# A change to a kernel

A Trainium2 kernel in raw Bass. Each change is traced through the code before it is run; then its result is given, and at the end why.

## The inputs

From the reference program:

~~~python
D_MODEL = 1024
BATCH = 1
SEQ = 512
DEPTH = 1
CHUNK = 64
Q_BLOCK = 128
EPS = 1e-6
DIFF_HEADS = 8
DIFF_DH = 64
DIFF_W = DIFF_HEADS * 2 * DIFF_DH
CH_HEADS = 8
CH_DH = 64
CH_W = CH_HEADS * CH_DH
CH_LEFT = 8
REL_CLIP = 128
PEER_HEADS = 8
PEER_NKEYS = 128
PEER_NEXP = PEER_NKEYS * PEER_NKEYS
PEER_DKEY = 128
PEER_TOPK = 16
PEER_BLOCK = 128
IN_SIZES = (DIFF_W, DIFF_W, DIFF_W, CH_W, CH_W, CH_W, D_MODEL, D_MODEL)
IN_COLS = sum(IN_SIZES)
IN_SPLITS = tuple(int(s) for s in np.cumsum(IN_SIZES)[:-1])
DEPTH_2 = 2
N_META = 16
N_MIXERS = 3
LEAD_PAD = (-N_META) % CHUNK
RMS_EPS = 1e-6
D_FF = 4 * D_MODEL
GDN_QK_HEADS = 8
GDN_V_HEADS = 16
GDN_HEAD_DIM = 128
GDN_CONV = 4
GDN_QK_DIM = GDN_QK_HEADS * GDN_HEAD_DIM
GDN_V_DIM = GDN_V_HEADS * GDN_HEAD_DIM
GDN_CONV_DIM = 2 * GDN_QK_DIM + GDN_V_DIM
GDN_IN = GDN_CONV_DIM + GDN_V_DIM + 2 * GDN_V_HEADS
MLSTM_HEADS = 8
MLSTM_QK_DIM = D_MODEL // 2
MLSTM_V_DIM = D_MODEL
MLSTM_DQK = MLSTM_QK_DIM // MLSTM_HEADS
def setup_inputs(seed=0):
    out = dict(first_inputs(seed))
    for name, value in second_inputs(seed + 1).items():
        if name != "x":
            out[name + "_2"] = value
    return out
def setup_inputs(seed=0):
    import zlib
    import numpy as np
    out = dict(_drawn_inputs(seed))
    spreads = {}
    factors = {'b_gate': 8.0,
     'diff_lk1': 2.774,
     'diff_lq2': 2.903,
     'diff_subln_w': 4.244,
     'chunk_rel_bias': 6.502,
     'norm2_w': 8.0,
     'peer_u': 2.943,
     'gdn_norm_2': 4.399,
     'mlstm_norm_2': 27.931,
     'ffn_norm_2': 3.299}
    for name, (base, spread) in spreads.items():
        noise = np.random.default_rng([zlib.crc32(name.encode()), seed]).standard_normal(out[name].shape)
        drawn = base * np.exp(spread * noise) if base else spread * noise
        out[name] = jnp.asarray(drawn.astype(out[name].dtype))
    for name, factor in factors.items():
        out[name] = (out[name] * factor).astype(out[name].dtype)
    return out
~~~

## The kernel

This version passes the check below. Parts that the changes do not touch are left out, as marked.

~~~python
from contextlib import ExitStack
import math
import numpy as np
import concourse.bass as bass
from concourse import mybir
ALU = mybir.AluOpType
ACT = mybir.ActivationFunctionType
F32 = mybir.dt.float32
F32R = mybir.dt.float32r
U32 = mybir.dt.uint32
AX = mybir.AxisListType.X
NEG = -1.0e30
# ... lines 13 to 22 left out
SHARED = dict(
    mdec="dec", mqk="kk", mvt="vtr", mkt="ktr", mo="so", msn="sn", if_mm="ba_mm", mdup_mm="dup_mm",
    mcum="cum", mdd="dd", mw="attn", mke="ke", mst="st", mog="og", mlp="lpd", mnum="r",
    mdup="dup", ml_exp="dec_exp", ml_in="gdn_in", mec="ec", mdd_exp="dd_exp", mbv="vd", mn="vn", mden="o",
# ... lines 27 to 32 stand in the diff
    def __init__(self, nc, ctx):
        self.nc, self.ctx = nc, ctx
# ... lines 35 to 40 left out
    def count(self, name, key, by, engine):
        sem = SHARED.get(name, name)
        assert self.giver.setdefault(sem, engine) == engine, (name, key, engine, self.giver[sem])
        assert (name, key) not in self.value, (name, key)
        self.total[sem] = self.total.get(sem, 0) + by
        self.value[name, key] = self.total[sem]
class Issued:
    def __init__(self, engine, ins, by):
        self.engine, self.ins, self.by = engine, ins, by
    def then_inc(self, name, *key):
        s = self.engine.signals
        if self.ins is None:
            s.count(name, key, self.by, self.engine.name)
        else:
            self.ins.then_inc(s.sem(name), self.by)
class Engine:
# ... lines 57 to 59 left out
    def wait_ge(self, name, *key):
        if self.q is None:
            return
        v = self.signals.value[name, key]
        sem = SHARED.get(name, name)
        if v > self.seen.get(sem, 0):
            self.q.wait_ge(self.signals.sem(sem), v)
            self.seen[sem] = v
    def mm(self, out, l, r, start=True, stop=True):
        return Issued(self, self.q and self.q.matmul(out, l, r, start=start, stop=stop), 1)
    def tr(self, out, in_, ident):
        return Issued(self, self.q and self.q.transpose(out, in_, ident), 1)
    def act(self, out, in_, func, bias=None, scale=1.0, accum=None):
        if self.q is None:
            return Issued(self, None, 1)
        kw = dict(scale=scale)
        if bias is not None:
            kw["bias"] = bias
        if accum is not None:
            kw["accum_out"] = accum
        if func in (ACT.Exp, ACT.Ln):
            if self.table != EXP_AND_LN:
                self.nc.add_instruction(mybir.InstLoadActFuncSet(
                    act_func_set_id=EXP_AND_LN, name=self.nc.get_next_instruction_name(),
                    engine=mybir.EngineType.Activation))
            self.table = EXP_AND_LN
        elif func in (ACT.Silu, ACT.Gelu, ACT.Sigmoid, ACT.Tanh):
            self.table = None
        return Issued(self, self.q.activation(out, in_, func, **kw), 1)
    def copy(self, out, in_):
        return self.act(out, in_, ACT.Copy)
    def tt(self, out, a, b, op):
        return Issued(self, self.q and self.q.tensor_tensor(out, a, b, op), 1)
# ... lines 93 to 98 left out
    def stt(self, out, a, s, b, op0, op1):
        return Issued(self, self.q and self.q.scalar_tensor_tensor(
            out=out, in0=a, scalar=s, in1=b, op0=op0, op1=op1), 1)
# ... lines 102 to 106 left out
        return Issued(self, self.q and self.q.tensor_reduce(out=out, in_=in_, op=op, axis=AX), 1)
# ... lines 108 to 111 left out
    def match_replace(self, out, vals, in_):
        return Issued(self, self.q and self.q.match_replace(
            out=out, in_to_replace=vals, in_values=in_, imm_value=-3.0e38), 1)
    def scan(self, out, a, b):
# ... lines 116 to 121 stand in the diff
        return Issued(self, self.q and self.q.scalar_tensor_tensor(
            out=out, in0=a, scalar=1.0, in1=b, op0=ALU.mult, op1=ALU.mult, accum_out=total), 1)
    def gather(self, out, rows, in_):
        return Issued(self, self.q and self.q.indirect_dma_start(
            out, None, in_, bass.IndirectOffsetOnAxis(ap=rows, axis=0)), 16)
    def dma(self, out, in_):
        return Issued(self, self.q and self.q.dma_start(out, in_), 16)
class Ring:
    def __init__(self, bufs, last=None, given=()):
        self.bufs, self.at, self.slot, self.before = bufs, {}, {}, {}
        self.free = [(j, tuple(given)) for j in range(len(bufs))]
        self.last = last
    def can(self, below=99):
        return any(j < below for j, _ in self.free)
    def take(self, key, below=99):
        assert self.can(below), ("no buffer has been given back", key)
        assert key not in self.at, key
        n = next(n for n, (j, _) in enumerate(self.free) if j < below)
        j, given = self.free.pop(n)
        self.at[key], self.slot[key], self.before[key] = self.bufs[j], j, given
        if self.last is not None:
            self.before[key] = self.last.get(self.bufs[j], ())
        return self.bufs[j]
    def give(self, key, *given):
        j = self.slot[key]
        self.free.append((j, given))
        if self.last is not None:
            self.last[self.bufs[j]] = given
def clear(engine, ring, key):
    for signal in ring.before[key]:
        engine.wait_ge(*signal)
    return ring.at[key]
def weave(main, side):
    for k in side:
        for _ in range(k):
            next(main, None)
    for _ in main:
# ... lines 159 to 162 left out
        live.sort(key=lambda s: (s[0] / s[3], s[1]))
# ... lines 164 to 231 left out
CONST_SMALL = ["ident", "mask", "lev0", "lev1", "lev2", "lev3", "lev4", "lev5", "iota"]
# ... lines 233 to 237 left out
        self.pieces = pieces
# ... lines 239 to 245 stand in the diff
        base_at = (nc.sbuf_base + 63) // 64 * 64
        NCOL = (nc.sbuf_usable_end - base_at) // 4 - 64
        ctx.enter_context(nc.sbuf_tensor("slab", [128, NCOL + 16], F32))
        PS = [ctx.enter_context(nc.psum_tensor(f"bank{i}", [128, 512], F32))[:, :] for i in range(8)]
        top = [0]
        n_alloc = [0]
        def alloc(name, *dims, dt=F32):
            n = int(np.prod(dims))
            o = top[0]
            top[0] += n
            assert top[0] <= NCOL, (name, top[0], NCOL)
            n_alloc[0] += 1
            a = nc.alloc_sbuf_tensor_at(f"{name}_{n_alloc[0]}", [128, n], dt, offset=base_at + 4 * o,
                                        align_bytes=4)[:, :]
            if len(dims) == 2:
                return a.rearrange("p (a b) -> p a b", a=dims[0])
            if len(dims) == 3:
                return a.rearrange("p (a b c) -> p a b c", a=dims[0], b=dims[1])
            return a
# ... lines 265 to 267 left out
        def do(kind, *args):
            ORDER.append((kind, args))
# ... lines 270 to 283 left out
        def send():
# ... lines 285 to 350 left out
        CST = alloc("cst", 9, 128)
        CS = {n: CST[:, i, :] for i, n in enumerate(CONST_SMALL)}
        CB_ = alloc("cols", 210)
        ROWP = alloc("rows", 8)
        IDENT = CS["ident"]
# ... lines 356 to 362 left out
        SQ = Ring([alloc("sq", 512) for _ in range(2)])
# ... lines 364 to 370 left out
        PA = banks(3, 4, 5, 6, 7)
# ... lines 372 to 374 left out
        def rms(key, ring, parts, n, scale, needs=()):
# ... lines 376 to 715 left out
        ROW_STEPS = []
# ... lines 717 to 720 left out
        def used(n):
            kind, k = ROW_STEPS[n]
            return ("dot", k) if kind == "u" else ("rsum", k)
        def rows(first, last):
# ... lines 725 to 729 left out
            for n in range(first, last):
# ... lines 731 to 733 left out
                kind, k = ROW_STEPS[n]
# ... lines 735 to 948 left out
        def three(ap, g):
            return ap[:, 3 * g:3 * g + 3, :]
        def b3(c128):
            return c128.unsqueeze(1).to_broadcast([128, 3, 128])
        def four(ap, g):
            return three(ap, g).rearrange("p c (h i) -> p c h i", h=2)
        def ps3(ps):
            return ps[:, 0:384].rearrange("p (c x) -> p c x", c=3)
# ... lines 957 to 961 left out
        RB = alloc("rb", 9, 64)[0:16]
        CUM = alloc("cum", 9, 64)[0:16]
        BC = alloc("bc", 9, 8)
        NBE = alloc("nbe", 9, 8)
# ... lines 966 to 973 stand in the diff
        XC = Ring([alloc("xc", 532) for _ in range(1)])
# ... lines 975 to 978 left out
        KD2 = alloc("xr", 9, 128)
        XR = Ring([three(KD2, g) for g in range(3)])
        RO = Ring([alloc("ro", 384) for _ in range(2)])
        BB, TA = alloc("bb", 9, 128), alloc("ta", 9, 128)
        work = top[0]
        RR = [alloc("rr", 9, 64)[0:16] for _ in range(3)]
        DUP = Ring([alloc("dup", 9, 2, 64)[0:16] for _ in range(2)])
        RST = alloc("rst", 576)[0:16]
        NA = alloc("na", 2)
        end = top[0]
# ... lines 989 to 994 stand in the diff
        def gates_gdn():
            do("gdn_load")
            do("gdn_zero")
            yield 1
            for n in range(2):
                for hf in range(2):
                    PA.take(("ba", n, hf))
                    PA.give(("ba", n, hf), ("ba", n, hf))
                    do("ba", n, hf)
                    yield 1
# ... lines 1005 to 1010 stand in the diff
                PA.take(("dup", n))
                do("gdn_dup", n)
                DUP.give(n, ("dup_mm", n))
# ... lines 1014 to 1019 stand in the diff
            def step():
# ... lines 1021 to 1107 left out
                    sums_part("ffn0", *x)
                OX.give(p, ("dense", g))
# ... lines 1110 to 1146 stand in the diff
                    PA.take(("x", p, lv, g))
                    XR.take((p, lv, g))
                    do("level_x", p, lv, g)
# ... lines 1150 to 1158 stand in the diff
                    XR.give((p, lv, g), ("tmm", p, lv, g))
                    yield 1
# ... lines 1161 to 1194 left out
        def scan_gdn(p):
            ST.take(p)
            for c in range(9):
# ... lines 1198 to 1214 left out
                PA.give(("so", p, c), ("o", p, c))
                if c < 8:
                    for d in range(2):
# ... lines 1218 to 1229 stand in the diff
            if 0 <= t - 3 < 8:
# ... lines 1231 to 1233 left out
        for t in range(11):
            streams = [(dense_gdn(t), 64 * (t < 8) + 32 * (2 <= t < 10) + 32 * (t > 2))]
# ... lines 1236 to 1242 stand in the diff
        ffn(0)
# ... lines 1244 to 1264 left out
        gates_done = (("mdup", 2, 1),)
# ... lines 1266 to 1440 left out
        for t in range(6):
            streams = [(dense_ml(t), 64 * (t < 4) + 32 * (1 <= t < 5) + 32 * (t > 1))]
# ... lines 1443 to 1450 left out
        def program(e, steps):
            for kind, args in ORDER:
                if kind in steps:
                    steps[kind](*args)
        def scratch_of(g):
            return scratch[g]
        def row_bcast(pe, row, h0, g, ps):
            v = ps[:, 0:384].rearrange("p (c h i) -> p c h i", c=3, h=2)
            nh = row.shape[0]
            for d in range(2):
                i = pe.mm(v[:, :, d, :], IDENT[0:nh, h0 + d:h0 + d + 1].to_broadcast([nh, 128]),
                          row[:, 3 * g:3 * g + 3, :])
            return i
        def cols_of(src, lv, o):
            b = 1 << lv
            return src.rearrange("p (m r) -> p m r", r=2 * b)[:, :, o:o + b]
        def pe_program(pe):
# ... lines 1468 to 1570 left out
            def onehot(tb, q8):
# ... lines 1572 to 1574 left out
                for q in range(2):
# ... lines 1576 to 1578 left out
                    i.then_inc("ohmm", tb, q8, q)
            def ba(n, hf):
# ... lines 1581 to 1590 left out
            def gdn_dup(n):
                ps = PS[clear(pe, PA, ("dup", n))]
                pe.wait_ge("dupx", n, 1)
                d = DUP.at[n].rearrange("p c d i -> p c (d i)")
# ... lines 1595 to 1619 stand in the diff
                    i = pe.tr(ps[:, n * 128:(n + 1) * 128], flat_pair(VD.at[p])[:, 3 * g + n, :], IDENT)
                i.then_inc("vtr", p, g)
            def keys_out(p, g):
                ps = PS[clear(pe, PA, ("ke", p, g))]
# ... lines 1624 to 1635 stand in the diff
                if lv == 1:
                    pe.wait_ge("ta0", p, g)
                else:
                    pe.wait_ge("ta", p, lv - 1, g)
                for n in range(3):
                    i = pe.mm(ps[:, n * 128:(n + 1) * 128], BB[:, 3 * g + n, :], TA[:, 3 * g + n, :])
                i.then_inc("xmm", p, lv, g)
# ... lines 1643 to 1662 stand in the diff
                for d in range(2):
                    i = pe.mm(ps[d * 64:d * 64 + 64, 0:128], KS.at[p][:, c, :], ST.at[p][:, d, :])
                i.then_inc("ksm", p, c)
            def scan_v(p, c):
# ... lines 1667 to 1669 left out
                else:
                    pe.wait_ge("bv", p, 0)
                pe.wait_ge("tb", p, 5, c // 3)
                pe.mm(ps[:, 0:128], TB.at[p][:, c, :],
                      RC.at[p, c] if c else flat_pair(VD.at[p])[:, 0, :]).then_inc("vnm", p, c)
            def scan_s(p, c):
# ... lines 1676 to 1678 left out
                pe.wait_ge("attn", p, c // 3)
                i = pe.mm(po[:, 0:128], vn, DD.at[p][:, c, :], True, c == 0)
                if c:
                    pe.wait_ge("qe", p, c // 3)
# ... lines 1683 to 1731 left out
            def ml_state(p, c):
# ... lines 1733 to 1737 left out
                pe.mm(ps[:, 128:256], KE1.at[p][:, c, :], ONES).then_inc("msn", p, c)
            def ml_scan(p, c):
# ... lines 1740 to 1746 left out
                bv, dd, ec = BV1.at[p][:, c, :], DD1.at[p][:, c, :], EC1.at[p][:, c, :]
                for x, o in ((bv, 0), (ONES, 128)):
                    i = pe.mm(ps[:, o:o + 128], x, dd, True, c == 0)
                    if c:
                        i = pe.mm(ps[:, o:o + 128], ST1.at[p, c][:, o:o + 128], ec, False, True)
                i.then_inc("mo", p, c)
            program(pe, dict(
# ... lines 1754 to 1760 stand in the diff
            def fence(i):
# ... lines 1762 to 1767 left out
            def split(n):
# ... lines 1769 to 1773 left out
                for k in range(0, 8, s.parts):
                    dv.wait_ge("w_hi", n, k)
                    dv.tt(lo[:, k:k + s.parts, :], raw[:, k:k + s.parts, :], hi[:, k:k + s.parts, :].bitcast(F32),
                          ALU.subtract).then_inc("w_lo_dv", n, k)
# ... lines 1778 to 2013 left out
            def gdn_exp():
                dv.wait_ge("dup", 0, 1)
                dv.wait_ge("dec_exp", 2)
                dv.stt(NBE, NBE, -1.0, BC, ALU.mult, ALU.mult).then_inc("nbe", 0)
            def conv(p, n):
# ... lines 2019 to 2022 left out
                dv.ts(yc, xc[:, 3:531], col("conv", 4 * blk + 3), None, ALU.mult).then_inc("conv", p, n, 3)
                for s in (2, 1, 0):
                    dv.wait_ge("conv", p, n, s + 1)
                    dv.stt(yc, xc[:, s:s + 528], col("conv", 4 * blk + s), yc, ALU.mult, ALU.add).then_inc(
                        "conv", p, n, s)
            def l2(p, n):
# ... lines 2029 to 2031 left out
                dv.wait_ge("rinv", "l2", p, n, 1)
                dv.wait_ge("gz", 16)
                dv.stt(dst[:, 0, 48:64], yc[:, 0:16], sc, r[:, 0:16], ALU.mult, ALU.mult).then_inc("qk", p, n, 0)
# ... lines 2035 to 2067 stand in the diff
            def level_x(p, lv, g):
                x = clear(dv, XR, (p, lv, g))
                dv.wait_ge("xmm", p, lv, g)
# ... lines 2071 to 2087 stand in the diff
                dv.wait_ge("bv", p, c // 3)
                dv.stt(rc, PS[PA.at["ks", p, c]][:, 0:128], NBE[:, c, p:p + 1], flat_pair(VD.at[p])[:, c, :],
                       ALU.mult, ALU.add).then_inc("r", p, c)
            def scan_s(p, c):
# ... lines 2092 to 2096 left out
                for d in range(2):
# ... lines 2098 to 2101 left out
                    else:
                        dv.stt(st[:, d, :], st[:, d, :], LB[:, c, 2 * p + d:2 * p + d + 1], ps,
                               ALU.mult, ALU.add).then_inc("st", p, c, d)
            def gdn_gate(p, g):
# ... lines 2106 to 2111 left out
            def gdn_split(p, e):
# ... lines 2113 to 2140 left out
            def ml_decay(p, g):
                dd = clear(dv, DD1, p)
# ... lines 2143 to 2147 left out
            def ml_pairs(p, g):
                dd, ke = DD1.at[p], clear(dv, KE1, p)
# ... lines 2150 to 2165 left out
            def ml_div(p, g):
# ... lines 2167 to 2170 left out
                dv.recip(three(den, g), three(den, g)).then_inc("mdv", p, g, 1)
                dv.wait_ge("mdv", p, g, 1)
                dv.tt(three(v2, g), three(v2, g), three(den, g), ALU.mult).then_inc("mnum", p, g)
# ... lines 2174 to 2180 left out
            def ml_split(p, e):
                oh, ol = OX1.at[p]
                dv.wait_ge("mogh", p, e)
                dv.tt(ol[:, e, :], ZM.at[p][:, e, 48:576], oh[:, e, :].bitcast(F32), ALU.subtract).then_inc(
                    "mogl", p, e)
            program(dv, dict(
                fence=fence, constants=constants, split=split, norm=norm, resid=resid, lam=lam, scores=scores,
                weigh=weigh, att_split=att_split, gated=gated, merge=merge, top16=top16, pairs=pairs, picked=picked,
# ... lines 2189 to 2196 stand in the diff
        def ac_program(ac):
# ... lines 2198 to 2201 left out
            def constants():
                ac.dma(CB_, X["cols"][:, :]).then_inc("const", 0)
                ac.dma(ROWP[0:16, 0:4], X["rows"][:, :]).then_inc("const", 1)
                ac.dma(CST, X["cst"].rearrange("p (a b) -> p a b", a=9)).then_inc("const", 2)
                ac.dma(H[:, :, 0:16], X["meta"].rearrange("p (k t) -> p k t", k=8)).then_inc("meta", 0)
                ac.wait_ge("ones", 1)
            def split(n):
# ... lines 2209 to 2211 left out
                ac.wait_ge(f"raw{RAWR.slot[n]}", n)
                for k in range(0, 8, s.parts):
                    ac.copy(hi[:, k:k + s.parts, :], raw[:, k:k + s.parts, :]).then_inc("w_hi", n, k)
# ... lines 2215 to 2248 left out
            def x_load():
# ... lines 2250 to 2380 left out
            def ba(n, hf):
# ... lines 2382 to 2401 left out
            def gdn_dup(n):
                ac.wait_ge("dup_mm", n)
                to_cols(PS[PA.at["dup", n]], 16, (BC, CC, LC, None)[n], LB if n == 3 else None, "dup", n)
            def gdn_exp():
# ... lines 2406 to 2409 left out
            def gdn_take(p, n, hf):
# ... lines 2411 to 2414 left out
                if n < 4:
                    xc = clear(ac, XC, (p, n))
                    ac.wait_ge("dense", g)
                    ac.copy(xc[:, 3 + a:3 + b], ps).then_inc("gdn_in", p, n, hf)
# ... lines 2419 to 2422 left out
            def conv_v(p, n):
                vb, yc = clear(ac, VD, p), YC.at[p, n]
                ac.wait_ge("conv", p, n, 0)
# ... lines 2426 to 2428 left out
            def conv_qk(p, n):
                yc = YC.at[p, n]
# ... lines 2431 to 2447 stand in the diff
                ac.copy(vn, PS[PA.at["vn", p, c]][:, 0:128]).then_inc("vn", p, c)
            def gdn_split(p, e):
                oh, _ = clear(ac, OX, p)
                ac.wait_ge("og", p, 2, 1)
                ac.copy(oh[:, e, :], ZG.at[p][:, e, 48:576]).then_inc("ogh", p, e)
            def scan_s(p, c):
                ac.wait_ge("so", p, c)
                ac.copy(flat_pair(VD.at[p])[:, c, :], PS[PA.at["so", p, c]][:, 0:128]).then_inc("o", p, c)
            def gw_load():
                ac.dma(GWT, X["w_if"].rearrange("p (k f) -> p k f", k=8)).then_inc("if_w", 0)
            def ml_load():
                ac.dma(RST1, X["reset"][0:8, :]).then_inc("mrst", 0)
            def gw_split():
                ac.wait_ge("if_w", 0)
                ac.copy(GWH, GWT).then_inc("gwh", 0)
# ... lines 2463 to 2500 left out
            def ml_decay(p, g):
                ec = clear(ac, EC1, p)
                ac.wait_ge("mdec", p, g)
                ac.act(three(ec, g), ps3(PS[PA.at["mdec", p, g]]), ACT.Exp).then_inc("mec", p, g)
            def ml_pairs(p, g):
                dd, bv = DD1.at[p], clear(ac, BV1, p)
                ac.wait_ge("mddm", p, g)
                ac.act(three(dd, g), three(dd, g), ACT.Exp).then_inc("mdd_exp", p, g)
                ac.wait_ge("mvt", p, g)
                ac.copy(three(bv, g), ps3(PS[PA.at["mvt", p, g]])).then_inc("mbv", p, g)
            def ml_scan(p, c):
# ... lines 2512 to 2514 left out
                ac.copy(flat_pair(VD1.at[p])[:, c, :], ps[:, 0:128]).then_inc("mn", p, c)
                ac.act(den[:, c, :], ps[:, 128:256], ACT.Abs).then_inc("mden", p, c)
            def ml_split(p, e):
                oh, _ = clear(ac, OX1, p)
                ac.wait_ge("mog", p, 2, 1)
                ac.copy(oh[:, e, :], ZM.at[p][:, e, 48:576]).then_inc("mogh", p, e)
            program(ac, dict(
                fence=fence, constants=constants, split=split, rms_sum=rms_sum, rms_squares=rms_squares, rms_part=rms_part, rms_inv=rms_inv, norm=norm, x_load=x_load, meta_in=meta_in, lam=lam, att_copy=att_copy,
                att_vt=att_vt, exps=exps, transp=transp, att_out=att_out, att_split=att_split, gate=gate,
# ... lines 2524 to 2531 stand in the diff
            def fence(i):
# ... lines 2533 to 2539 left out
            def split(n):
# ... lines 2541 to 2545 left out
                for k in range(0, 8, s.parts):
                    po.wait_ge("w_hi", n, k)
                    po.tt(lo[:, k:k + s.parts, :], raw[:, k:k + s.parts, :], hi[:, k:k + s.parts, :].bitcast(F32),
                          ALU.subtract).then_inc("w_lo_po", n, k)
# ... lines 2550 to 2556 left out
            def row(n):
                kind, k = ROW_STEPS[n]
# ... lines 2559 to 2567 left out
            def gdn_dup(n):
# ... lines 2569 to 2576 left out
                po.wait_ge("ba", 0, 1)
                if n:
                    po.wait_ge("cum", 0)
                for x in range(2):
                    po.tcopy(d[:, :, x, :], (RB, CUM, RR[0], RR[2])[n]).then_inc("dupx", n, x)
            def gdn_zero():
# ... lines 2583 to 2589 left out
            def keys_twice(p):
                if p:
                    po.wait_ge("tmm", p - 1, 5, 2)
                po.wait_ge("qk", p, 1, 1)
# ... lines 2594 to 2609 stand in the diff
                po.wait_ge("m", p, 0, g)
                po.tt(three(tb, g), b3(IDENT), three(tb, g), ALU.subtract).then_inc("tb0", p, g)
            def times_z(key):
# ... lines 2613 to 2644 left out
            def ml_decay(p, g):
                q2, dd, ec = flat_pair(QD1.at[p]), DD1.at[p], EC1.at[p]
                po.wait_ge("mdd", p, g, 0)
                po.tt(three(dd, g), three(dd, g), b3(CS["mask"]), ALU.add).then_inc("mddm", p, g)
                po.wait_ge("mec", p, g)
                po.wait_ge("ml_in", p, 0, 1, 1)
# ... lines 2651 to 2657 stand in the diff
                s = SLABS[n]
                buf = clear(sp, RAWR, n)
                sp.dma(buf, X[s.name][s.i]).then_inc(f"raw{RAWR.slot[n]}", n)
            def g_load(g):
                gj = clear(sp, GJ, g)
                for signal in g_done:
                    sp.wait_ge(*signal)
                sp.dma(gj.rearrange("p b j t -> p b (j t)"), scratch_of(g)).then_inc(f"gj{GJ.slot[g]}", g)
            def fetch(g):
                fs = clear(sp, FS, g)
# ... lines 2668 to 2673 stand in the diff
                sp.wait_ge("out", 0)
            def x_load():
                for n in (0, 2):
                    sp.dma(H[:, 2 * n:2 * n + 2, 16:528], X["x"].rearrange("p (k t) -> p k t", k=8)[
                        :, 2 * n:2 * n + 2, :]).then_inc(f"x_in{n}", 0)
# ... lines 2679 to 2685 stand in the diff
        block = ctx.enter_context(nc.Block())
        block.sync(lambda e: sp_program(Engine("sp", nc, signals, e)))
# ... lines 2688 to 2691 left out
def kernel(**inputs):
    import concourse.bacc as bacc
    from concourse.bass_utils import run_bass_kernel_spmd as run
    I = {k: np.asarray(v) for k, v in inputs.items()}
# ... lines 2696 to 2707 left out
    conv = I["gdn_conv_2"][0]
# ... lines 2709 to 2714 left out
    rows = np.zeros((16, 4), np.float32)
# ... lines 2716 to 2751 left out
    X = {n: nc.dram_tensor("in_" + n, a.shape, F32, kind="ExternalInput").ap() for n, a in arr.items()}
# ... lines 2753 to 2759 stand in the diff
~~~

## The check

Each version is built for the chip and then run in the instruction-level simulator with its race detector on. The run must end, and the outputs must be finite and agree with the reference within bounds. A version can fail by a data race, a semaphore race, a deadlock, NaN or inf, wrong values, a read of memory that it has not written, or a refusal by the build. The simulator fills memory that was never written with NaN and refuses most reads of bytes that still belong to an earlier tile.

## Change 1, to the kernel above

~~~diff
--- before.py
+++ after.py
@@ -27,6 +27,7 @@
     mz="gz", mrr="rr", mdupx="dupx", mddm="ddm", mqe="qe", mrz="rz", mrst="rst", if_w="ba_w", gwh="bah", gwl="bal")
 SHARED.update(oh="xh", mh="xh", ogh="xh", mogh="xh", ol="xl", ml="xl", ogl="xl", mogl="xl", gmax="gsum", gsub="gsum")
 SHARED["if"] = "ba"
+SHARED.update(rows0="gj0", rows1="gj1", beta0="fs0", beta1="fs1", rows_out="g_out0", ecum="ba")
 SHARED.update(dot="eq", rw="eq", rsum="eq", row_add="eq", list="eq", xt_mm="tk", row_tr="tk", xt="gexp", rgelu="gexp",
               x_in0="gj0", x_in2="gj1", lq="fs0", nd="fs1", x_in1="spill0", x_in3="spill1", ab="eq", abf="eq", cand="eq", if_f="eq", picked="eq", top_c="eq")
 class Signals:
@@ -116,6 +117,8 @@
         return Issued(self, self.q and self.q.tensor_tensor_scan(out, a, b, 0.0, ALU.mult, ALU.add), 1)
     def mset(self, out, v):
         return Issued(self, self.q and self.q.memset(out, v), 1)
+    def squares(self, out, in_):
+        return Issued(self, self.q and self.q.transpose(out, in_), 1)
     def drain(self):
         return Issued(self, self.q and self.q.drain(), 1)
     def dot(self, out, a, b, total):
@@ -239,7 +242,7 @@
 class Slab:
     def __init__(self, name, i):
         self.name, self.i = name, i
-def build(nc, X, out, scratch, scratch2):
+def build(nc, X, out, scratch, scratch2, scratch3):
     ctx = ExitStack()
     with ctx:
         signals = Signals(nc, ctx)
@@ -966,8 +969,9 @@
         CC = alloc("cc", 9, 8)
         LC = alloc("lc", 9, 8)
         LB = alloc("lb", 9, 16)
-        QS = Ring([alloc("q", 9, 64) for _ in range(2)])
-        KS = Ring([alloc("k", 9, 64) for _ in range(3)])
+        QK = alloc("qk", 5, 9, 64)
+        QS = Ring([QK[:, i, :, :] for i in (1, 3)])
+        KS = Ring([QK[:, i, :, :] for i in (0, 2, 4)])
         VD = Ring([alloc("vd", 9, 2, 64) for _ in range(3)])
         ZG = Ring([alloc("z", 2, 576)])
         OX = Ring([alloc2("og", 2, 528)])
@@ -989,6 +993,14 @@
         top[0] = work
         gates_done = (("dup", 3, 1), ("nbe", 0))
         QE, DD, TB, KE = (Ring([alloc(n, 9, 128) for _ in range(2)], given=gates_done) for n in ("qe", "dd", "tb", "ke"))
+        for pair in range(8):
+            QE.at[pair], DD.at[pair] = QE.bufs[pair % 2], DD.bufs[pair % 2]
+        def rows_in(p, g):
+            do("rows_in", p, g)
+        def beta_in(m):
+            if m < 24:
+                SQ.take(("beta", m // 3, m % 3))
+                do("beta_in", m // 3, m % 3)
         assert top[0] >= end
         PJ = {}
         out_ready = set()
@@ -1005,6 +1017,7 @@
             do("gdn_softplus")
             yield 2
             do("gdn_decay")
+            do("rows_out")
             yield 4
             for n in range(4):
                 DUP.take(n)
@@ -1014,6 +1027,11 @@
                 PA.give(("dup", n), ("dup", n, 1))
                 yield 2
             do("gdn_exp")
+            for p in range(2):
+                for g in range(3):
+                    rows_in(p, g)
+            beta_in(0)
+            beta_in(1)
             yield 1
         def dense_gdn(t):
             later = []
@@ -1110,37 +1128,26 @@
             for _, f in later:
                 f()
         def levels_gdn(p):
-            DD.take(p), TB.take(p), KE.take(p), QE.take(p)
+            TB.take(p), KE.take(p)
             do("keys_twice", p)
             for g in range(3):
-                PA.take(("dec", p, g))
                 do("decay", p, g)
-                PA.give(("dec", p, g), ("dd", p, g, 0))
+            yield 1
+            for g in range(3):
+                for n in ("kk", "vt"):
+                    PA.take((n, p, g))
+                do("pair", p, g)
+                PA.give(("kk", p, g), ("attn", p, g))
+                PA.give(("vt", p, g), ("bv", p, g))
+                SQ.give(("beta", p, g), ("bb", p, g, 1))
+                beta_in(3 * p + g + 2)
                 yield 1
-            for g in range(3):
-                for n in ("rb", "kk"):
-                    PA.take((n, p, g))
-                do("pair_kk", p, g)
-                PA.give(("kk", p, g), ("bb", p, g, 0))
-                PA.give(("rb", p, g), ("bb", p, g, 1))
-                yield 1
-            for g in range(3):
-                for n in ("kq", "vt"):
-                    PA.take((n, p, g))
-                do("pair_kq", p, g)
-                PA.give(("kq", p, g), ("attn", p, g))
-                PA.give(("vt", p, g), ("bv", p, g))
-                yield 1
-            QS.give(p, ("kq", p, 2), ("qe", p, 2))
+            QS.give(p, ("kk", p, 2), ("qe", p, 2))
             for g in range(3):
                 PA.take(("ke", p, g))
                 do("keys_out", p, g)
                 PA.give(("ke", p, g), ("ke", p, g))
-                yield 1
-            for g in range(3):
-                PA.take(("lev0", p, g))
                 do("level0", p, g)
-                PA.give(("lev0", p, g), ("ta0", p, g))
                 yield 1
             for lv in range(1, 6):
                 for g in range(3):
@@ -1150,9 +1157,6 @@
                     PA.give(("x", p, lv, g), ("x", p, lv, g))
                     yield 1
                 for g in range(3):
-                    if lv < 5:
-                        PA.take(("pd", p, lv, g))
-                        PA.give(("pd", p, lv, g), ("ta", p, lv, g))
                     PA.take(("pt", p, lv, g))
                     do("level_t", p, lv, g)
                     PA.give(("pt", p, lv, g), ("tb", p, lv, g))
@@ -1218,12 +1222,12 @@
                         PA.give(("sn", p, c, d), ("st", p, c, d))
                 VN.give((p, c), ("sn", p, c, 1) if c < 8 else ("so", p, 8))
                 yield 1
+                if c % 3 == 2 and p < 6:
+                    rows_in(p + 2, c // 3)
                 if c in (3, 6):
                     out_squares(p, c // 3 - 1)
             KS.give(p, ("ksm", p, 8))
             ST.give(p, ("so", p, 8))
-            QE.give(p, ("so", p, 8))
-            DD.give(p, ("so", p, 8))
             TB.give(p, ("vnm", p, 8))
             KE.give(p, ("sn", p, 7, 1))
         def scans(t):
@@ -1236,7 +1240,7 @@
             if t == 0:
                 streams.append((gates_gdn(), 20))
             if 0 <= t - 1 < 8:
-                streams.append((levels_gdn(t - 1), 45))
+                streams.append((levels_gdn(t - 1), 37))
             if t > 1:
                 streams.append((scans(t), 10 * (t > 2) + 26 * (t < 10)))
             merge(*streams)
@@ -1595,25 +1599,15 @@
                 for c in range(9):
                     i = pe.mm(ps[:, c * 16:(c + 1) * 16], d[:, c, :], IDENT[0:16, 0:16])
                 i.then_inc("dup_mm", n)
-            def decay(p, g):
-                ps = PS[clear(pe, PA, ("dec", p, g))]
-                pe.wait_ge("cum", 0)
-                row_bcast(pe, CUM, 2 * p, g, ps).then_inc("dec", p, g)
-            def pair_kk(p, g):
-                ps = PS[clear(pe, PA, ("rb", p, g))]
-                row_bcast(pe, RB, 2 * p, g, ps).then_inc("rb", p, g)
+            def pair(p, g):
                 ps = PS[clear(pe, PA, ("kk", p, g))]
                 pe.wait_ge("kd", p)
-                k = KS.at[p]
+                pe.wait_ge("qk", p, 0, 1)
+                first, second = sorted((2 * KS.slot[p], 2 * QS.slot[p] + 1))
                 for n in range(3):
-                    i = pe.mm(ps[:, n * 64:n * 64 + 64], KD2[:, 3 * g + n, :], k[:, 3 * g + n, :])
+                    i = pe.mm(ps[:, n * 128:(n + 1) * 128].rearrange("p (e i) -> p e i", e=2),
+                              KD2[:, 3 * g + n, :], QK[:, first:second + 1:second - first, 3 * g + n, :])
                 i.then_inc("kk", p, g)
-            def pair_kq(p, g):
-                ps = PS[clear(pe, PA, ("kq", p, g))]
-                pe.wait_ge("qk", p, 0, 1)
-                for n in range(3):
-                    i = pe.mm(ps[:, n * 64:n * 64 + 64], KD2[:, 3 * g + n, :], QS.at[p][:, 3 * g + n, :])
-                i.then_inc("kq", p, g)
                 ps = PS[clear(pe, PA, ("vt", p, g))]
                 pe.wait_ge("vd", p, 3, 1)
                 for n in range(3):
@@ -1624,12 +1618,6 @@
                 for n in range(3):
                     i = pe.mm(ps[:, n * 128:(n + 1) * 128], KD2[:, 3 * g + n, :], IDENT)
                 i.then_inc("ktr", p, g)
-            def level0(p, g):
-                ps = PS[clear(pe, PA, ("lev0", p, g))]
-                pe.wait_ge("tb0", p, g)
-                for n in range(3):
-                    i = pe.tr(ps[:, n * 128:(n + 1) * 128], TB.at[p][:, 3 * g + n, :], IDENT)
-                i.then_inc("lev0", p, g)
             def level_x(p, lv, g):
                 ps = PS[clear(pe, PA, ("x", p, lv, g))]
                 pe.wait_ge("bb", p, g, 1)
@@ -1643,20 +1631,16 @@
             def level_t(p, lv, g):
                 x = XR.at[p, lv, g]
                 b = 1 << lv
-                def part(key, lhs, rhs, o):
-                    ps = PS[clear(pe, PA, (key, p, lv, g))]
-                    pe.wait_ge("x", p, lv, g)
-                    if lv == 1:
-                        pe.wait_ge("tb0", p, g)
-                    else:
-                        pe.wait_ge("tb", p, lv - 1, g)
-                    for n in range(3):
-                        i = pe.mm(ps[:, n * 64:n * 64 + 64].rearrange("p (m r) -> p m r", r=b),
-                                  lhs(n), cols_of(rhs(n), lv, o))
-                    return i
-                if lv < 5:
-                    part("pd", lambda n: TB.at[p][:, 3 * g + n, :], lambda n: x[:, n, :], 0).then_inc("dmm", p, lv, g)
-                part("pt", lambda n: x[:, n, :], lambda n: TB.at[p][:, 3 * g + n, :], b).then_inc("tmm", p, lv, g)
+                ps = PS[clear(pe, PA, ("pt", p, lv, g))]
+                pe.wait_ge("x", p, lv, g)
+                if lv == 1:
+                    pe.wait_ge("tb0", p, g)
+                else:
+                    pe.wait_ge("tb", p, lv - 1, g)
+                for n in range(3):
+                    i = pe.mm(ps[:, n * 64:n * 64 + 64].rearrange("p (m r) -> p m r", r=b),
+                              x[:, n, :], cols_of(TB.at[p][:, 3 * g + n, :], lv, b))
+                i.then_inc("tmm", p, lv, g)
             def scan_r(p, c):
                 ps = PS[clear(pe, PA, ("ks", p, c))]
                 pe.wait_ge("st", p, c - 1, 1)
@@ -1754,7 +1738,7 @@
                 fence=fence, constants=constants, dense=dense, rms_sum=rms_sum, rms_total=rms_total, rms_part=rms_part, att_vt=att_vt, scores=scores, transp=transp,
                 values=values, key_scores=key_scores, weights=weights, x_rows=x_rows, row_sums=row_sums,
                 onehot=onehot, ba=ba,
-                gdn_dup=gdn_dup, decay=decay, pair_kk=pair_kk, pair_kq=pair_kq, keys_out=keys_out, level0=level0,
+                gdn_dup=gdn_dup, pair=pair, keys_out=keys_out,
                 level_x=level_x, level_t=level_t, scan_r=scan_r, scan_v=scan_v, scan_s=scan_s, ml_if=ml_if,
                 ml_dup=ml_dup, ml_decay=ml_decay, ml_pairs=ml_pairs, ml_state=ml_state, ml_scan=ml_scan))
         def dv_program(dv):
@@ -2035,33 +2019,33 @@
                 dv.stt(dst[:, 1:9, :], yc[:, 16:528].rearrange("p (c i) -> p c i", i=64), sc,
                        r[:, 16:528].rearrange("p (c i) -> p c i", i=64), ALU.mult, ALU.mult).then_inc("qk", p, n, 1)
             def decay(p, g):
-                dd = clear(dv, DD, p)
-                dv.wait_ge("nbe", 0)
-                dv.wait_ge("ec", p, g)
-                dv.tt(three(dd, g), ps3(PS[PA.at["dec", p, g]]),
-                      CC[:, 3 * g:3 * g + 3, p:p + 1].to_broadcast([128, 3, 128]), ALU.subtract).then_inc(
-                    "dd", p, g, 0)
-            def pair_kk(p, g):
-                pk = PS[PA.at["kk", p, g]][:, 0:192].rearrange("p (c i) -> p c i", c=3).unsqueeze(2).to_broadcast(
-                    [128, 3, 2, 64])
+                dd = DD.at[p]
+                dv.wait_ge("dup", 1, 1)
+                dv.wait_ge(f"rows{(3 * p + g) % 2}", p, g, 1)
+                for c in range(3 * g, 3 * g + 3):
+                    dv.stt(dd[:, c, :], dd[:, c, :], CC[:, c, p:p + 1], CS["mask"], ALU.subtract, ALU.add).then_inc(
+                        "dd", p, c)
+            def pair(p, g):
+                k_first = KS.slot[p] <= QS.slot[p]
+                kk, kq = (PS[PA.at["kk", p, g]][:, 0:384].rearrange("p (c e i) -> p c e i", c=3, e=2)[
+                    :, :, e, :].unsqueeze(2).to_broadcast([128, 3, 2, 64]) for e in ((0, 1) if k_first else (1, 0)))
                 if p:
                     dv.wait_ge("xmm", p - 1, 5, 2)
                 dv.wait_ge("kk", p, g)
                 dv.wait_ge("dd_exp", p, g)
-                dv.tt(four(BB, g), pk, four(DD.at[p], g), ALU.mult).then_inc("bb", p, g, 0)
-                dv.wait_ge("rb", p, g)
+                dv.tt(four(BB, g), kk, four(DD.at[p], g), ALU.mult).then_inc("bb", p, g, 0)
+                dv.wait_ge(f"beta{SQ.slot['beta', p, g]}", p, g)
                 dv.wait_ge("bb", p, g, 0)
-                dv.tt(three(BB, g), ps3(PS[PA.at["rb", p, g]]), three(BB, g), ALU.mult).then_inc("bb", p, g, 1)
-            def pair_kq(p, g):
-                pk = PS[PA.at["kq", p, g]][:, 0:192].rearrange("p (c i) -> p c i", c=3).unsqueeze(2).to_broadcast(
-                    [128, 3, 2, 64])
-                dv.wait_ge("kq", p, g)
-                dv.tt(four(DD.at[p], g), pk, four(DD.at[p], g), ALU.mult).then_inc("attn", p, g)
+                beta = SQ.at["beta", p, g][:, 0:384].rearrange("p (c x) -> p c x", c=3)
+                dv.tt(three(BB, g), beta, three(BB, g), ALU.mult).then_inc("bb", p, g, 1)
+                dv.tt(four(DD.at[p], g), kq, four(DD.at[p], g), ALU.mult).then_inc("attn", p, g)
                 dv.wait_ge("vtr", p, g)
+                dv.wait_ge("dup", 0, 1)
                 dv.tt(three(flat_pair(VD.at[p]), g), ps3(PS[PA.at["vt", p, g]]),
                       BC[:, 3 * g:3 * g + 3, p:p + 1].to_broadcast([128, 3, 128]), ALU.mult).then_inc("bv", p, g)
             def keys_out(p, g):
                 ke = clear(dv, KE, p)
+                dv.wait_ge("dec_exp", 0)
                 dv.wait_ge("ktr", p, g)
                 dv.tt(three(ke, g), ps3(PS[PA.at["ke", p, g]]),
                       LC[:, 3 * g:3 * g + 3, p:p + 1].to_broadcast([128, 3, 128]), ALU.mult).then_inc("ke", p, g)
@@ -2071,17 +2055,18 @@
                 dv.tt(x, ps3(PS[PA.at["x", p, lv, g]]), b3(CS[f"lev{lv}"]), ALU.mult).then_inc("x", p, lv, g)
             def level_t(p, lv, g):
                 b = 1 << lv
-                def less(key, what, t, o):
-                    pd = PS[PA.at[key, p, lv, g]][:, 0:192].rearrange("p (m r) -> p m r", r=b)
-                    to = cols_of(three(t, g).rearrange("p c x -> p (c x)"), lv, o)
-                    return dv.tt(to, to, pd, ALU.subtract)
-                if lv == 1:
-                    dv.wait_ge("ta0", p, g)
+                pt = PS[PA.at["pt", p, lv, g]][:, 0:192].rearrange("p (m r) -> p m r", r=b)
+                tb = three(TB.at[p], g).rearrange("p c x -> p (c x)")
+                to = cols_of(tb, lv, b)
+                dv.wait_ge("tmm", p, lv, g)
+                dv.tt(to, to, pt, ALU.subtract).then_inc("tb", p, lv, g)
                 if lv < 5:
-                    dv.wait_ge("dmm", p, lv, g)
-                    less("pd", "dmm", TA, 0).then_inc("ta", p, lv, g)
-                dv.wait_ge("tmm", p, lv, g)
-                less("pt", "tmm", TB.at[p], b).then_inc("tb", p, lv, g)
+                    dv.wait_ge("tb", p, lv, g)
+                    dv.squares(three(TA, g).rearrange("p c x -> p (c x)"), tb).then_inc("ta", p, lv, g)
+            def level0(p, g):
+                dv.wait_ge("tb0", p, g)
+                dv.squares(three(TA, g).rearrange("p c x -> p (c x)"),
+                           three(TB.at[p], g).rearrange("p c x -> p (c x)")).then_inc("ta0", p, g)
             def scan_r(p, c):
                 rc = clear(dv, RC, (p, c))
                 dv.wait_ge("ksm", p, c)
@@ -2189,8 +2174,8 @@
                 pick=pick, weights=weights, low=low, listed=listed, row_dot=row_dot, row_weight=row_weight,
                 row_sum=row_sum, row_sums=row_sums, onehot=onehot, gelu=gelu, weighted=weighted,
                 relu2=relu2, ba_split=ba_split, gdn_softplus=gdn_softplus, gdn_decay=gdn_decay,
-                gdn_exp=gdn_exp, conv=conv, l2=l2, decay=decay, pair_kk=pair_kk, pair_kq=pair_kq, keys_out=keys_out,
-                level_x=level_x, level_t=level_t, scan_r=scan_r, scan_s=scan_s, gdn_gate=gdn_gate,
+                gdn_exp=gdn_exp, conv=conv, l2=l2, decay=decay, pair=pair, keys_out=keys_out,
+                level0=level0, level_x=level_x, level_t=level_t, scan_r=scan_r, scan_s=scan_s, gdn_gate=gdn_gate,
                 gdn_split=gdn_split, gw_split=gw_split, gw_bias=gw_bias, ml_if=ml_if, ml_softplus=ml_softplus, ml_logf=ml_logf,
                 ml_decay=ml_decay, ml_pairs=ml_pairs, ml_state=ml_state, ml_div=ml_div, ml_gate=ml_gate,
                 ml_split=ml_split))
@@ -2431,17 +2416,14 @@
                 ac.wait_ge("conv", p, n, 0)
                 ac.act(yc, yc, ACT.Silu).then_inc("silu", p, n)
             def decay(p, g):
-                if p:
-                    ac.wait_ge("xmm", p - 1, 5, 2)
-                ac.wait_ge("dec", p, g)
-                ac.act(three(TA, g), ps3(PS[PA.at["dec", p, g]]), ACT.Exp).then_inc("ec", p, g)
-            def pair_kk(p, g):
-                ac.wait_ge("ddm", p, g)
+                ac.wait_ge("dd", p, 3 * g + 2)
                 ac.act(three(DD.at[p], g), three(DD.at[p], g), ACT.Exp).then_inc("dd_exp", p, g)
-            def level0(p, g):
-                ac.wait_ge("lev0", p, g)
-                ac.wait_ge("qe", p, g)
-                ac.copy(three(TA, g), ps3(PS[PA.at["lev0", p, g]])).then_inc("ta0", p, g)
+            def rows_out():
+                ac.wait_ge("cum", 0)
+                ac.act(RR[1], CUM, ACT.Exp).then_inc("ecum", 0)
+                ac.wait_ge("ecum", 0)
+                for i, x in enumerate((CUM, RR[1], RB)):
+                    ac.dma(scratch3[i].rearrange("c h i -> h c i"), x).then_inc("rows_out", i)
             def scan_v(p, c):
                 vn = clear(ac, VN, (p, c))
                 ac.wait_ge("vnm", p, c)
@@ -2524,8 +2506,8 @@
                 merge=merge, keys=keys, query=query, spill=spill, key_scores=key_scores, weights=weights, listed=listed, x_rows=x_rows, row_gelu=row_gelu, g_out=g_out,
                 onehot=onehot, gelu=gelu, weighted=weighted, relu2=relu2,
                 gdn_load=gdn_load, ba_load=ba_load, gw_load=gw_load, ba_split=ba_split, ba=ba, gdn_softplus=gdn_softplus, gdn_dup=gdn_dup,
-                gdn_exp=gdn_exp, gdn_take=gdn_take, conv_v=conv_v, conv_qk=conv_qk, decay=decay, pair_kk=pair_kk,
-                level0=level0, scan_v=scan_v, scan_s=scan_s, gdn_split=gdn_split,
+                gdn_exp=gdn_exp, gdn_take=gdn_take, conv_v=conv_v, conv_qk=conv_qk, decay=decay, rows_out=rows_out,
+                scan_v=scan_v, scan_s=scan_s, gdn_split=gdn_split,
                 ml_load=ml_load, gw_split=gw_split, ml_if=ml_if, ml_softplus=ml_softplus, ml_dup=ml_dup, ml_exp=ml_exp,
                 ml_take=ml_take, ml_decay=ml_decay, ml_pairs=ml_pairs, ml_scan=ml_scan, ml_split=ml_split))
         def po_program(po):
@@ -2594,16 +2576,12 @@
                 po.tcopy(KD2.rearrange("p c (d i) -> p c d i", d=2),
                          KS.at[p].unsqueeze(2).to_broadcast([128, 9, 2, 64])).then_inc("kd", p)
             def decay(p, g):
-                dd = DD.at[p]
-                po.wait_ge("dd", p, g, 0)
-                po.tt(three(dd, g), three(dd, g), b3(CS["mask"]), ALU.add).then_inc("ddm", p, g)
-            def pair_kq(p, g):
-                qe = clear(po, QE, p)
+                qe = QE.at[p]
                 q = QS.at[p][:, 3 * g:3 * g + 3, :].unsqueeze(2).to_broadcast([128, 3, 2, 64])
                 po.wait_ge("qk", p, 0, 1)
-                po.wait_ge("ec", p, g)
-                po.tt(four(qe, g), q, four(TA, g), ALU.mult).then_inc("qe", p, g)
-            def keys_out(p, g):
+                po.wait_ge(f"rows{(3 * p + g) % 2}", p, g, 1)
+                po.tt(four(qe, g), q, four(qe, g), ALU.mult).then_inc("qe", p, g)
+            def pair(p, g):
                 tb = clear(po, TB, p)
                 po.wait_ge("bb", p, g, 1)
                 po.tt(three(tb, g), three(BB, g), b3(CS["lev0"]), ALU.mult).then_inc("m", p, 0, g)
@@ -2651,7 +2629,7 @@
                 po.tt(three(ec, g), three(ec, g), three(q2, g), ALU.mult).then_inc("mqe", p, g)
             program(po, dict(
                 fence=fence, constants=constants, split=split, att_bias=att_bias, row=row,
-                gdn_dup=gdn_dup, gdn_zero=gdn_zero, keys_twice=keys_twice, decay=decay, pair_kq=pair_kq, keys_out=keys_out, times_z=times_z,
+                gdn_dup=gdn_dup, gdn_zero=gdn_zero, keys_twice=keys_twice, decay=decay, pair=pair, times_z=times_z,
                 ml_dup=ml_dup, ml_zero=ml_zero, ml_decay=ml_decay))
         def sp_program(sp):
             def send(n):
@@ -2668,6 +2646,25 @@
                 for n in range(4):
                     sp.wait_ge(f"spill{n}", 4 * g + n)
                 sp.dma(fs, scratch2[4 * g:4 * g + 4].rearrange("j p t -> p j t")).then_inc(f"fs{FS.slot[g]}", g)
+            def rows_in(p, g):
+                m = 3 * p + g
+                name = f"rows{m % 2}"
+                if p < 2:
+                    sp.wait_ge("dup", 3, 1)
+                    sp.wait_ge("nbe", 0)
+                    sp.wait_ge("rows_out", 2)
+                else:
+                    sp.wait_ge("so", p - 2, 3 * g + 2)
+                if m > 1:
+                    sp.wait_ge(name, (m - 2) // 3, (m - 2) % 3, 1)
+                for i, x in enumerate((DD.at[p], QE.at[p])):
+                    sp.dma(three(x, g), scratch3[i, 3 * g:3 * g + 3, 2 * p:2 * p + 2, :].rearrange(
+                        "c h i -> c (h i)").partition_broadcast(128)).then_inc(name, p, g, i)
+            def beta_in(p, g):
+                b = clear(sp, SQ, ("beta", p, g))[:, 0:384]
+                sp.wait_ge("rows_out", 2)
+                sp.dma(b.rearrange("p (c x) -> p c x", c=3), scratch3[2, 3 * g:3 * g + 3, 2 * p:2 * p + 2, :].rearrange(
+                    "c h i -> c (h i)").partition_broadcast(128)).then_inc(f"beta{SQ.slot['beta', p, g]}", p, g)
             def store():
                 sp.wait_ge("resid", len(GROUPS) - 1)
                 sp.dma(out.rearrange("p (k t) -> p k t", k=8), H[:, :, 16:528]).then_inc("out", 0)
@@ -2679,7 +2676,7 @@
             def lam_load():
                 sp.dma(LQ, X["lq"].rearrange("p (k t) -> p k t", k=4)).then_inc("lq", 0)
                 sp.dma(ND, X["negdist"][:, :]).then_inc("nd", 0)
-            program(sp, dict(x_load=x_load, lam_load=lam_load, send=send, g_load=g_load, fetch=fetch, store=store))
+            program(sp, dict(x_load=x_load, lam_load=lam_load, send=send, g_load=g_load, fetch=fetch, rows_in=rows_in, beta_in=beta_in, store=store))
         programs = dict(sp=sp_program, pe=pe_program, dv=dv_program, ac=ac_program, po=po_program)
         for name, write in programs.items():
             write(Engine(name, nc, signals))
@@ -2753,7 +2750,8 @@
     out = nc.dram_tensor("out_0", (128, 4096), F32, kind="ExternalOutput").ap()
     scratch = nc.dram_tensor("scratch", (32, 128, NT // 32, 128), F32, kind="Internal").ap()
     scratch2 = nc.dram_tensor("scratch2", (4 * AHEAD, 128, NT), F32, kind="Internal").ap()
-    build(nc, X, out, scratch, scratch2)
+    scratch3 = nc.dram_tensor("scratch3", (3, 9, 16, 64), F32, kind="Internal").ap()
+    build(nc, X, out, scratch, scratch2, scratch3)
     r = run(nc, [{"in_" + n: a for n, a in arr.items()}], core_ids=[0])
     got = r.results[0]["out_0"]
     return c(got.reshape(128, 8, 512).transpose(2, 1, 0)).reshape(1, 512, 1024)
~~~

### Trace

1. Hunks in order.
- SHARED: rows0/1 go on gj0/gj1, beta0/1 on fs0/fs1, rows_out on g_out0, ecum on ba.
- Engine: `squares`, a VectorE transpose. `build` gains scratch3.
- QS and KS become slices of one QK (5×9×64).
- QE and DD leave their rings; pair parity picks the buffer. rows_in and beta_in are added, beta in SQ slots.
- gates_gdn: rows_out, six rows_in and two beta_in. levels_gdn: pair replaces pair_kk and pair_kq; banks dec, rb, kq, lev0 and pd go. scan_gdn: rows_in(p+2).
- PE: decay and level0 go, and pair does kk and kq in one N=128 matmul. DVE: per-chunk `stt`, TA by transpose. ACT: rows_out. Pool: qe in decay, tb in pair. SP: DMA loads. Kernel: scratch3 (3,9,16,64).

2. Is the new TA right? The Trainium skill states that a VectorE transpose turns each 32×32 block independently, not the full 128×128. `level0` follows `IDENT - BB*lev0`, so TB has 2-wide diagonal blocks. Level lv joins blocks of b=1<<lv into 2b. The last transpose is under `if lv < 5`, so at lv=4, with blocks of 32. Block edges fall on multiples of 32 and all else is zero, so the blockwise result equals the full transpose. 384 columns are 12 blocks. Level 5 makes no TA, and none is read later.

3. Order around TA and TB. `squares` waits `tb`, p, lv, g; level 0 waits `tb0`. PE level_x waits `ta0` or `ta`, lv-1. TA overwrite at lv: DVE level_x has waited `xmm`, p, lv, g. For the next pair, the ACT wait on `xmm`, p-1,5,2 is removed; DVE `pair` keeps the same wait, ahead of level0 in the same queue. TB's next write at lv+1 waits `tmm`, which hangs on x, xmm and ta. Each dropped wait has a successor here or guarded an access that is gone.

4. DD and QE reuse. rows_in(2,0) waits `so`,0,2; rows_in(2,2) waits `so`,0,8; the last, rows_in(7,2), waits `so`,5,8. `so` follows the PE reads of DD[:,c] and QE[:,c], which waited `attn` and `qe`; those in turn follow the Exp, the bb read and Pool's write. QE chunk 0 is never read by PE, but chunk 1 waits the whole group's qe. The reuse is ordered.

5. First loads. QE.bufs[0] covers columns 0–1151 of work, where RR[0] and RR[1] lie (576 each). SP waits `dup`,3,1, `nbe`,0 and `rows_out`,2. The last is the full count of all three DMAs, so RR[1] has been read before it is overwritten. ACT waits `cum` before Exp, then `ecum` on sem ba. That value lies above the earlier ba increments, so it also covers RB. RR[1]'s other users are in left-out lines.

6. Values. rows_out stores [h,c,i] into "c h i"; rows_in reads "c (h i)" for heads 2p and 2p+1. The old row_bcast put head 2p+d at v[:,c,d,:]: same order. `stt` gives dd−CC+mask, as the old two instructions did. exp(CUM) taken before broadcasting equals the old Exp of the broadcast.

7. Do two DMAs on one semaphore mix? rows{m%2} carries two DMAs per m, and each consumer waits the second one's key, both counts in full. SP waits m−2's full value before m reissues: m=0 and 1 are free, m=2 waits (0,0,1), m=23 waits (7,0,1). The Trainium skill warns that intermediate values say nothing of what landed; none is waited on. beta has one DMA in flight per slot, since clear waits bb of the previous holder, which itself waited that beta.

8. Givers: gj and fs are incremented from SP, as are rows and beta. g_out is an ACT step, so is rows_out; ba's increments are in left-out ACT lines. `dd` stays on DVE; ta0 moves wholly to DVE and the printed SHARED lines give it no partner.

9. QK slice: k slot 0, q slot 0: 0:2:1 gives 0,1. k slot 2, q slot 0: first=1, second=4, 1:5:3 gives 1,4. k slot 0, q slot 1: 0,3. `k_first` is k<=q, matching 2k<2q+1. KS is covered by `kd` (after qk p,1,1), QS by `qk`,p,0,1. Output 3×128 columns fit one bank. DVE reads kk and kq from PSUM with an SBUF partner, so one PSUM input each. The bank is returned on `attn`, the later of the two reads on that queue.

10. KD2 is overlaid by XR. All three keys_out precede level_x on PE, and DVE writes x only after `xmm`; matmuls complete in program order, so the ktr reads are done. Pool's next keys_twice keeps its `tmm`,p-1,5,2 wait.

11. Removed waits: `nbe` in decay returns through rows_in(0..1). `dup`,1,1 covers CC and `dup`,0,1 covers BC. LC: DVE passed `dec_exp`,2 in gdn_exp before any keys_out.

12. Can SQ run out? beta_in(0) and (1) hold both slots, and each give is followed at once by beta_in(3p+g+2), until m=22 and 23 are the last. A take of SQ by l2 or out_squares during t=1..7 would trip `no buffer has been given back`. Those bodies and `rms` are left out, so whether they use SQ is not shown; RO (384 wide) exists beside it. This remains the open risk. By t=9 all betas are given, before ffn0's sums at the end.

13. Deadlock: each wait refers to something earlier in ORDER. rows_in(p) is issued in scan p−2 at t=p, decay(p) at t=p+1; beta m+2 comes after pair m. Yields are 1+3+3+30=37, matching the new weight.

14. No printed line yields a fault. The riskiest new access is the DMA overwrite of DD and QE, closed by `sp.wait_ge("so", p - 2, 3 * g + 2)`. Should it fail, a refusal at build over SQ is the first candidate. Forecast: pass.

Verdict before the run: it passes the check (chance of passing: 70 in 100).

### Result

The version passed the check. It also gave the right result on a Trainium2 chip.

## Why change 1 passed

A near version deadlocked:

~~~text
DeadlockException: Deadlock detected!
simulate(): machine quiescent with 62 timeline(s) still parked — deadlock:
  core 0 I-1200: parked on SemWait { wait: SyncWait { sync_type: semaphore, id: 119, ant_name: Some("s_dup"), wait_mode: sem_ge_imm, wait_value: Some(13), wait_reg: None }, receive_overhead_ns: 0 }
  core 0 I-12726: parked on SemWait { wait: SyncWait { sync_type: semaphore, id: 171, ant_name: Some("s_attn"), wait_mode: sem_ge_imm, wait_value: Some(1), wait_reg: None }, receive_overhead_ns: 29 }
~~~

From that version to this one:

~~~diff
--- before.py
+++ after.py
@@ -2651,6 +2651,6 @@
                 name = f"rows{m % 2}"
                 if p < 2:
-                    for signal in gates_done:
-                        sp.wait_ge(*signal)
+                    sp.wait_ge("dup", 3, 1)
+                    sp.wait_ge("nbe", 0)
                     sp.wait_ge("rows_out", 2)
                 else:
~~~

The place most easily broken is the first load of pair buffers on SP. `sp_program` runs after the whole of `build` has traced its steps, and by then `gates_done = (("mdup", 2, 1),)` has replaced `(("dup", 3, 1), ("nbe", 0))`. A loop over that name inside `rows_in` therefore waits for a gate signal of the later mLSTM part, not for the GDN gates.

The passing lines name the signals outright: `sp.wait_ge("dup", 3, 1)` and `sp.wait_ge("nbe", 0)`. Both come before the loads in the program.

The near version differs only there. `mdup="dup"` puts the mLSTM signal on the same semaphore, which fits I-1200, parked on `s_dup` at 13. That it is SP's wait is likely; the message names no engine. Without the loads, `dd`, `dd_exp` and `attn` never come, which fits I-12726 parked on `s_attn` at 1, while the mLSTM gates lie behind that work. The rule is from the code: a Python closure reads a name when it is called.

The `TB` and `KE` rings were safe with the old tuple because `given=gates_done` was evaluated before the reassignment.

The trace in hindsight. The forecast was right. Step 5 decided the first loads: it quotes `dup`,3,1, `nbe`,0 and `rows_out`,2 and shows that RR[1] is read before it is overwritten. Step 13 closed deadlock by the order of the steps, which holds for the literal keys; no step noted that `gates_done` is bound anew later, the trap the near version fell into. Step 12 left SQ open because `l2`, `out_squares` and `rms` are left out; the pass settles that the build finds a buffer at every take. Steps 5 and 8 rested partly on left-out users of RR[1] and of `ba`; the run raised no complaint there.

To carry over. When a wait moves into a function that runs after the whole program is laid out, check whether a name it reads, such as a tuple of signals, is assigned again later; a later phase's signal there makes a cycle when that signal lies behind the work that the wait holds back.
